# A change to a kernel

A Trainium2 kernel in Tile. Each change is traced through the code before it is run; then its result is given, and at the end why.

## The reference

~~~python
import math
import jax, jax.numpy as jnp
from jax import lax
import numpy as np
D_MODEL = 2048
BATCH = 1
SEQ = 1024
DEPTH = 1
HEAD_DIM = 64
N_Q_HEADS = D_MODEL // 128
N_KV_HEADS = 4
Q_PER_KV = N_Q_HEADS // N_KV_HEADS
ATTN_W = N_Q_HEADS * HEAD_DIM
KV_W = N_KV_HEADS * HEAD_DIM
WINDOW = 128
BLOCK = 128
SSM_W = D_MODEL // 2
GROUP = 16
N_GROUPS = SSM_W // GROUP
STATE = 64
IN_SIZES = (ATTN_W, KV_W, KV_W, ATTN_W, SSM_W, SSM_W, D_MODEL, D_MODEL)
IN_W = sum(IN_SIZES)
NORM_EPS = 1e-6
kernel_name = "hybrid_swa_sink_s5_gated_merge"
def rms_norm(x, w):
    xf = x.astype(jnp.float32)
    y = xf * lax.rsqrt(jnp.mean(xf * xf, axis=-1, keepdims=True) + NORM_EPS)
    return (y * w.astype(jnp.float32)).astype(x.dtype)
def sliding_window_attention(q, k, v, sinks):
    b, l = q.shape[0], q.shape[1]
    nb = l // BLOCK
    qb = q.reshape(b, nb, BLOCK, N_KV_HEADS, Q_PER_KV, HEAD_DIM)
    kb = k.reshape(b, nb, BLOCK, N_KV_HEADS, HEAD_DIM)
    vb = v.reshape(b, nb, BLOCK, N_KV_HEADS, HEAD_DIM)
    k_prev = jnp.concatenate([jnp.zeros_like(kb[:, :1]), kb[:, :-1]], axis=1)
    v_prev = jnp.concatenate([jnp.zeros_like(vb[:, :1]), vb[:, :-1]], axis=1)
    kk = jnp.concatenate([k_prev, kb], axis=2)
    vv = jnp.concatenate([v_prev, vb], axis=2)
    scale = 1.0 / math.sqrt(HEAD_DIM)
    scores = jnp.einsum('bnqgrd,bnsgd->bngrqs', qb, kk).astype(jnp.float32) * scale
    q_loc = jnp.arange(BLOCK)[:, None] + BLOCK
    k_loc = jnp.arange(2 * BLOCK)[None, :]
    diff = q_loc - k_loc
    k_abs = (jnp.arange(nb)[:, None, None] - 1) * BLOCK + k_loc[None]
    valid = (diff >= 0)[None] & (diff < WINDOW)[None] & (k_abs >= 0)
    scores = jnp.where(valid[None, :, None, None], scores, -1e30)
    sink = jnp.broadcast_to(
        sinks.astype(jnp.float32).reshape(1, 1, N_KV_HEADS, Q_PER_KV, 1, 1),
        scores.shape[:-1] + (1,))
    probs = jax.nn.softmax(jnp.concatenate([scores, sink], axis=-1), axis=-1)[..., :-1]
    out = jnp.einsum('bngrqs,bnsgd->bnqgrd', probs.astype(v.dtype), vv)
    return out.reshape(b, l, ATTN_W)
def s5_ssm(u, A_re, A_im, log_dt, B_re, B_im, C_re, C_im, D_skip):
    dt = jnp.exp(log_dt)[:, None]
    mag = jnp.exp(dt * A_re)
    ab_re = mag * jnp.cos(dt * A_im)
    ab_im = mag * jnp.sin(dt * A_im)
    num_re = ab_re - 1.0
    num_im = ab_im
    den = A_re * A_re + A_im * A_im
    cf_re = (num_re * A_re + num_im * A_im) / den
    cf_im = (num_im * A_re - num_re * A_im) / den
    bu_re = jnp.einsum('blgh,gph->blgp', u, B_re)
    bu_im = jnp.einsum('blgh,gph->blgp', u, B_im)
    b_re = cf_re * bu_re - cf_im * bu_im
    b_im = cf_re * bu_im + cf_im * bu_re
    a_re = jnp.broadcast_to(ab_re, b_re.shape)
    a_im = jnp.broadcast_to(ab_im, b_im.shape)
    def combine(e1, e2):
        a1r, a1i, b1r, b1i = e1
        a2r, a2i, b2r, b2i = e2
        return (a2r * a1r - a2i * a1i,
                a2r * a1i + a2i * a1r,
                a2r * b1r - a2i * b1i + b2r,
                a2r * b1i + a2i * b1r + b2i)
    _, _, s_re, s_im = lax.associative_scan(combine, (a_re, a_im, b_re, b_im), axis=1)
    y = (jnp.einsum('blgp,ghp->blgh', s_re, C_re)
         - jnp.einsum('blgp,ghp->blgh', s_im, C_im)
         + D_skip * u)
    return y
def setup_inputs(seed: int = 0) -> dict:
    key = jax.random.key(seed)
    ks = jax.random.split(key, 20)
    f32 = jnp.float32
    n = jnp.arange(STATE, dtype=f32)
    x = jax.random.normal(ks[0], (BATCH, SEQ, D_MODEL), f32)
    norm_w = 1.0 + 0.02 * jax.random.normal(ks[1], (D_MODEL,), f32)
    w_in = jax.random.normal(ks[2], (D_MODEL, IN_W), f32) * D_MODEL ** -0.5
    q_norm_w = 1.0 + 0.02 * jax.random.normal(ks[3], (HEAD_DIM,), f32)
    k_norm_w = 1.0 + 0.02 * jax.random.normal(ks[4], (HEAD_DIM,), f32)
    sinks = jax.random.normal(ks[5], (N_Q_HEADS,), f32)
    w_attn_proj = jax.random.normal(ks[6], (ATTN_W, D_MODEL), f32) * ATTN_W ** -0.5
    A_re = -0.5 + 0.01 * jax.random.normal(ks[7], (N_GROUPS, STATE), f32)
    A_im = math.pi * n[None, :] + 0.01 * jax.random.normal(ks[8], (N_GROUPS, STATE), f32)
    log_dt = jax.random.uniform(ks[9], (N_GROUPS,), f32, math.log(1e-3), math.log(1e-1))
    b_scale = (2.0 * GROUP) ** -0.5
    B_re = jax.random.normal(ks[10], (N_GROUPS, STATE, GROUP), f32) * b_scale
    B_im = jax.random.normal(ks[11], (N_GROUPS, STATE, GROUP), f32) * b_scale
    c_scale = (2.0 * STATE) ** -0.5
    C_re = jax.random.normal(ks[12], (N_GROUPS, GROUP, STATE), f32) * c_scale
    C_im = jax.random.normal(ks[13], (N_GROUPS, GROUP, STATE), f32) * c_scale
    D_skip = jax.random.normal(ks[14], (N_GROUPS, GROUP), f32)
    w_glu = jax.random.normal(ks[15], (SSM_W, 2 * SSM_W), f32) * SSM_W ** -0.5
    b_glu = 0.01 * jax.random.normal(ks[16], (2 * SSM_W,), f32)
    w_ssm_proj = jax.random.normal(ks[17], (SSM_W, D_MODEL), f32) * SSM_W ** -0.5
    w_out = jax.random.normal(ks[18], (D_MODEL, D_MODEL), f32) * D_MODEL ** -0.5
    return {"x": x, "norm_w": norm_w, "w_in": w_in, "q_norm_w": q_norm_w,
            "k_norm_w": k_norm_w, "sinks": sinks, "w_attn_proj": w_attn_proj,
            "A_re": A_re, "A_im": A_im, "log_dt": log_dt, "B_re": B_re, "B_im": B_im,
            "C_re": C_re, "C_im": C_im, "D_skip": D_skip, "w_glu": w_glu,
            "b_glu": b_glu, "w_ssm_proj": w_ssm_proj, "w_out": w_out}
def reference(x, norm_w, w_in, q_norm_w, k_norm_w, sinks, w_attn_proj, A_re, A_im,
              log_dt, B_re, B_im, C_re, C_im, D_skip, w_glu, b_glu, w_ssm_proj, w_out):
    b, l, _ = x.shape
    split_pts = list(np.cumsum(IN_SIZES)[:-1])
    f32 = jnp.float32
    for _layer in range(DEPTH):
        h = rms_norm(x, norm_w)
        proj = h @ w_in
        q, k, v, a_gate, u, z, g_a, g_s = jnp.split(proj, split_pts, axis=-1)
        q = rms_norm(q.reshape(b, l, N_Q_HEADS, HEAD_DIM), q_norm_w)
        k = rms_norm(k.reshape(b, l, N_KV_HEADS, HEAD_DIM), k_norm_w)
        v = v.reshape(b, l, N_KV_HEADS, HEAD_DIM)
        attn = sliding_window_attention(q, k, v, sinks)
        y_a = (attn * jax.nn.silu(a_gate)) @ w_attn_proj
        u_g = u.reshape(b, l, N_GROUPS, GROUP).astype(f32)
        y_ssm = s5_ssm(u_g, A_re.astype(f32), A_im.astype(f32), log_dt.astype(f32),
                       B_re.astype(f32), B_im.astype(f32), C_re.astype(f32),
                       C_im.astype(f32), D_skip.astype(f32))
        y_ssm = jax.nn.gelu(y_ssm.reshape(b, l, SSM_W)).astype(x.dtype)
        glu_a, glu_b = jnp.split(y_ssm @ w_glu + b_glu, 2, axis=-1)
        y_s = (glu_a * jax.nn.sigmoid(glu_b) * jax.nn.silu(z)) @ w_ssm_proj
        merged = jax.nn.sigmoid(g_a) * y_a + jax.nn.sigmoid(g_s) * y_s
        x = x + merged @ w_out
    return x
_drawn_inputs = setup_inputs
def setup_inputs(seed=0):
    import zlib
    import numpy as np
    out = dict(_drawn_inputs(seed))
    spreads = {}
    factors = {'norm_w': 8.0,
     'q_norm_w': 8.0,
     'k_norm_w': 8.0,
     'sinks': 120.986,
     'A_re': 64.0,
     'A_im': 64.0,
     'log_dt': 64.0,
     'B_re': 64.0,
     'B_im': 64.0,
     'C_re': 64.0,
     'C_im': 64.0,
     'b_glu': 56.206}
    for name, (base, spread) in spreads.items():
        noise = np.random.default_rng([zlib.crc32(name.encode()), seed]).standard_normal(out[name].shape)
        drawn = base * np.exp(spread * noise) if base else spread * noise
        out[name] = __import__('jax').numpy.asarray(drawn.astype(out[name].dtype))
    for name, factor in factors.items():
        out[name] = (out[name] * factor).astype(out[name].dtype)
    return out
~~~

## The kernel

This version passes the check below. Parts that the changes do not touch are left out, as marked.

~~~python
import math
from contextlib import ExitStack
import numpy as np
import concourse.bass as bass
import concourse.tile as tile
from concourse import mybir
F32 = mybir.dt.float32
F32R = mybir.dt.float32r
I32 = mybir.dt.int32
U32 = mybir.dt.uint32
AF = mybir.ActivationFunctionType
ALU = mybir.AluOpType
AX = mybir.AxisListType
PSUM = bass.MemoryType.PSUM
DRAM = bass.MemoryType.DRAM
D = 2048
T = 1024
TH = 512
KT = 16
KC = 8
NG = 64
GB = 16
NCH = 128
NEG = -1e30
MAGIC = 12582912.0
RSQ = 1597463007.0
def _build(nc, tc, I, OUT, ctx):
    V, S, G, PE = nc.vector, nc.scalar, nc.gpsimd, nc.tensor
    cp = ctx.enter_context(tc.tile_pool(name="c", bufs=1))
    wp = ctx.enter_context(tc.tile_pool(name="w", bufs=2))
    hp = ctx.enter_context(tc.tile_pool(name="h", bufs=16))
    sp = ctx.enter_context(tc.tile_pool(name="s", bufs=3))
    pm = ctx.enter_context(tc.tile_pool(name="pm", bufs=3, space=PSUM))
    dp = ctx.enter_context(tc.tile_pool(name="d", bufs=1, space=DRAM))
# ... lines 35 to 43 stand in the diff
    def const(name, shape, pool=cp):
        t = pool.tile(list(shape), F32, name="c_" + name, bufs=1)
        nc.gpsimd.dma_start(t, I[name])
        return t
    nw = cp.tile([128, KT], F32, name="nw")
    nc.scalar.dma_start(nw, I["nw"])
    def load_const_r(name, shape):
        raw = sp.tile(list(shape), F32, tag="ev", name="cr_" + name)
        nc.gpsimd.dma_start(raw, I[name])
        t = atp.tile(list(shape), F32R, name="c_" + name, bufs=1)
        V.tensor_copy(t, raw)
        return t
    rstd = [cp.tile([128, TH], F32, name=f"rstd{h}") for h in range(2)]
    def split(src, hi, lo, src2=None):
        S.copy(hi, src)
        V.tensor_tensor(lo, src if src2 is None else src2, hi.bitcast(F32), op=ALU.subtract)
    def rsqrt(y, s, t):
        yi = y.bitcast(I32)
        V.tensor_scalar(yi, s.bitcast(I32), 1, None, op0=ALU.logical_shift_right)
        V.tensor_scalar(yi, yi, -1.0, RSQ, op0=ALU.mult, op1=ALU.add)
        for _ in range(3):
            V.tensor_tensor(t, y, y, op=ALU.mult)
            V.scalar_tensor_tensor(t, t, -0.5, s, op0=ALU.mult, op1=ALU.mult)
            V.scalar_tensor_tensor(y, t, 1.5, y, op0=ALU.add, op1=ALU.mult)
    def load_x(kt, h, tag="x", q=None):
        t = sp.tile([128, TH], F32, tag=tag, bufs=2 if tag == "x" else 3, name="x")
        (q or nc.sync).dma_start(t, I["xT"][kt, :, h * TH:(h + 1) * TH])
        return t
    def load_w(src, parts=1, hi=None, lo=None):
        raw = wp.tile([128, KC, 128], F32, tag="raw", name="wraw")
        if hi is None:
            hi = wp.tile([128, KC, 128], F32R, tag="whi", name="whi")
            lo = wp.tile([128, KC, 128], F32R, tag="wlo", name="wlo")
        for i in range(parts):
            k = slice(i * KC // parts, (i + 1) * KC // parts)
            nc.sync.dma_start(raw[:, k], src[:, k])
            split(raw[:, k], hi[:, k], lo[:, k])
        return hi, lo
    def proj(srcs, rh, rl, done=None):
        if done is not None:
            return done
        ps = pm.tile([128, TH], F32, tag="m", name="ps")
        last = len(srcs) * KC - 1
        for ci, src in enumerate(srcs):
            with tc.high_priority():
                hi, lo = load_w(src)
            for kk in range(KC):
                kt = ci * KC + kk
                PE.matmul(ps, hi[:, kk, :], rh[kt], start=(kt == 0), stop=False)
                PE.matmul(ps, hi[:, kk, :], rl[kt], start=False, stop=False)
            for kk in range(KC):
                kt = ci * KC + kk
                PE.matmul(ps, lo[:, kk, :], rh[kt], start=False, stop=(kt == last))
            yield
        return ps
    def win(n):
        return [I["w_in"][n, :, c * KC:(c + 1) * KC, :] for c in range(2)]
    def hT_tiles():
        return ([hp.tile([128, TH], F32R, tag="hh", name="hh") for _ in range(KT)],
                [hp.tile([128, TH], F32R, tag="hl", name="hl") for _ in range(KT)])
    def build_raw(h):
        hh, hl = [], []
        for kt in range(KT):
            x = load_x(kt, h, tag="ld" if kt % 2 else "x")
            a = hp.tile([128, TH], F32R, tag="hh", name="hh")
            b = hp.tile([128, TH], F32R, tag="hl", name="hl")
            S.activation(a, x, AF.Identity, scale=nw[:, kt:kt + 1])
            V.scalar_tensor_tensor(b, x, nw[:, kt:kt + 1], a.bitcast(F32), op0=ALU.mult, op1=ALU.subtract)
            hh.append(a)
            hl.append(b)
        return hh, hl
    def build_h(h):
        hh, hl = [], []
        for kt in range(KT):
            x = load_x(kt, h, tag="ld" if kt % 2 else "x")
            a = hp.tile([128, TH], F32R, tag="hh", name="hh")
            b = hp.tile([128, TH], F32R, tag="hl", name="hl")
            t = sp.tile([128, TH], F32, tag="ev", name="hn")
            V.scalar_tensor_tensor(t, x, nw[:, kt:kt + 1], rstd[h], op0=ALU.mult, op1=ALU.mult)
            split(t, a, b)
            hh.append(a)
            hl.append(b)
        return hh, hl
    def stats_close(h, acc, ps):
        PE.matmul(ps, onesD, acc, start=True, stop=True)
        s = sp.tile([128, TH], F32, tag="ev", name="ms")
        V.tensor_scalar(s, ps, 1e-6, None, op0=ALU.add)
        t = sp.tile([128, TH], F32, tag="ev", name="nt")
        rsqrt(rstd[h], s, t)
    def sigmoids(n0, dst, hh, hl, scale, a, b):
        for n in range(a, b):
            ps = yield from proj(win(n0 + n), hh, hl)
            sg = sp.tile([128, TH], F32, tag="ev", name="sg")
            V.tensor_tensor(sg, ps, scale, op=ALU.mult)
            S.activation(sg, sg, AF.Sigmoid)
            nc.gpsimd.dma_start(dst[n], sg)
    def gate(n0, dst, hh, hl, scale, by=None):
        for n in range(8):
            ps = yield from proj(win(n0 + n), hh, hl)
            sg = sp.tile([128, TH], F32, tag="ev", name="sg")
            x = sp.tile([128, TH], F32, tag="ev", name="gx")
            V.tensor_tensor(x, ps, scale, op=ALU.mult)
            S.activation(sg, x, AF.Sigmoid)
            V.tensor_tensor(sg, x, sg, op=ALU.mult)
            if by is not None:
                o = sp.tile([128, TH], F32, tag="ld", name="go")
                nc.sync.dma_start(o, by[n])
                V.tensor_tensor(sg, sg, o, op=ALU.mult)
            nc.gpsimd.dma_start(dst[n], sg)
    def uproj(h, hh, hl, done=(), early=0):
        for n in range(8):
            ps = yield from proj(win(12 + n), hh, hl, done[n] if n < len(done) else None)
            if n < early:
                raw = b0.tile([128, TH], F32, tag="x0", bufs=10, name="ur")
                S.copy(raw, ps)
                ps = raw
            ut = sp.tile([128, 8, 64], F32, tag="ev", name="ut")
            src = ps.rearrange("p (c j) -> p j c", j=8)
            V.tensor_tensor(ut, src, rstd[h].rearrange("p (c j) -> p j c", j=8), op=ALU.mult)
            nc.gpsimd.dma_start(UD[n, :, :, 64 * h:64 * h + 64].rearrange("j p c -> p j c"), ut)
    b0 = tc.alloc_tile_pool(name="b0", bufs=1)
# ... lines 165 to 180 left out
        a = hp.tile([128, TH], F32R, tag="hh", name="hh")
        b = hp.tile([128, TH], F32R, tag="hl", name="hl")
        S.activation(a, x, AF.Identity, scale=nw[:, kt:kt + 1])
# ... lines 184 to 187 left out
    def first(kt, n):
        hi, lo = w[n, kt // KC]
# ... lines 190 to 205 left out
    bg = const("bg", (128, 16))
    ps = p0.tile([128, TH], F32, tag="st", bufs=2, name="ps_st")
# ... lines 208 to 215 left out
                sq = sp.tile([128, TH], F32, tag="ev", name="sq")
# ... lines 217 to 219 left out
        ps = p0.tile([128, TH], F32, tag="st", bufs=2, name="ps_st")
        stats_close(1, acc, ps)
    KH, KL, VT, QS, RQ = [None] * 2, [None] * 2, [None] * 2, {}, {}
    def evac(ps, out, h):
        V.tensor_tensor(out, ps, rstd[h], op=ALU.mult)
# ... lines 225 to 231 left out
    def kvq(h, hh, hl):
        KH[h] = atp.tile([128, 4, TH], F32R, tag="kh", name="kh")
        KL[h] = atp.tile([128, 2, TH], F32R, tag="kl", name="kl")
        VT[h] = atp.tile([128, 4, 4, 128], F32R, tag="vt", name="vt")
        for p in range(2):
# ... lines 237 to 243 left out
            s = sp.tile([128, TH], F32, tag="ev", name="ks")
            V.tensor_scalar(s, pk, 1e-6, None, op0=ALU.add)
            y = sp.tile([128, TH], F32, tag="ev", name="ky")
            t = sp.tile([128, TH], F32, tag="ev", name="kt")
# ... lines 248 to 251 left out
            e, o = KH[h][:, 2 * p, :], KH[h][:, 2 * p + 1, :]
            S.copy(e[0:64], kk[0:64])
            S.copy(e[64:128], kk[0:64])
            S.copy(o[64:128], kk[64:128])
            S.copy(o[0:64], kk[64:128])
            V.tensor_tensor(KL[h][0:64, p, :], kk[0:64], e[0:64].bitcast(F32), op=ALU.subtract)
            V.tensor_tensor(KL[h][64:128, p, :], kk[64:128], o[64:128].bitcast(F32), op=ALU.subtract)
        for p in range(2):
            ps = yield from proj(win(2 + p), hh, hl)
            vn = atp.tile([128, TH], F32, tag="wk", bufs=4, name="vn")
            evac(ps, vn, h)
            pv = pa.tile([128, 4, 128], F32, tag="aux", name="pvt")
            for b in range(4):
                PE.transpose(pv[:, b, :], vn[:, b * 128:(b + 1) * 128], ident)
            pv4 = pv.rearrange("t b (k d) -> t b k d", k=2)
            split(pv4, VT[h][:, :, 2 * p:2 * p + 2, 0:64], VT[h][:, :, 2 * p:2 * p + 2, 64:128])
        for p in range(2):
            for r in range(4):
                ps = yield from proj(win(4 + 4 * p + r), hh, hl)
# ... lines 271 to 273 left out
                if r == 0:
                    pq = pa.tile([128, TH], F32, tag="aux", name="pq")
                c0 = 128 - 2 * r
                PE.matmul(pq, sel[:, c0:c0 + 128], a, start=(r == 0), stop=False)
                PE.matmul(pq, sel[:, c0:c0 + 128], b, start=False, stop=(r == 3))
                e = atp.tile([128, TH], F32R, tag="qs", bufs=10, name="qe")
                o = atp.tile([128, TH], F32R, tag="qs", bufs=10, name="qo")
                S.activation(e[0:64], qn[0:64], AF.Identity, scale=w8[0:64, 0:1])
                S.activation(o[64:128], qn[64:128], AF.Identity, scale=w8[64:128, 0:1])
                V.scalar_tensor_tensor(e[64:128], qn[0:64], w8[0:64, 0:1], e[0:64].bitcast(F32),
                                       op0=ALU.mult, op1=ALU.subtract)
                V.scalar_tensor_tensor(o[0:64], qn[64:128], w8[64:128, 0:1], o[64:128].bitcast(F32),
                                       op0=ALU.mult, op1=ALU.subtract)
                QS[h, p, r, 0], QS[h, p, r, 1] = e, o
            sq = atp.tile([8, TH], F32, tag="rqs", bufs=1, name="rqs")
            S.copy(sq, pq[0:8])
            pt = pa.tile([128, 4, 128], F32, tag="aux", name="prq")
            for b in range(4):
                PE.transpose(pt[:, b, 0:8], sq[:, b * 128:(b + 1) * 128], ident[0:8, 0:8])
            s = atp.tile([128, 4, 8], F32, tag="rs", bufs=2, name="rs")
            V.tensor_scalar(s, pt[:, :, 0:8], 1e-6, None, op0=ALU.add)
# ... lines 295 to 297 left out
            RQ[h, p] = y
    def attention(h):
        for p in range(2):
            for b in range(4):
                ao = atp.tile([128, 4, 128], F32, tag="ao", name="ao")
                for e in range(2):
                    yield from attention_block(h, p, b, e, ao)
                nc.gpsimd.dma_start(
                    AOD[h][4 * p:4 * p + 4, :, b * 128:(b + 1) * 128].rearrange("r c t -> c r t"), ao)
    def attention_block(h, p, b, e, ao):
        kv = 2 * p + e
        prev = (h, b - 1) if b else (h - 1, 3)
# ... lines 310 to 327 stand in the diff
        else:
            S.copy(sc, psc[:, :, 0:128])
        V.copy_predicated(sc, maskq.unsqueeze(1).to_broadcast([128, 4, 128]), psc[:, :, 128:256])
        m4 = atp.tile([128, 4], F32, tag="m4", name="m4")
        V.reduce_max(m4, sc, axis=AX.X)
        rq = RQ[h, p].rearrange("t b (r e) -> t b e r", e=2)[:, b, e, :]
        V.scalar_tensor_tensor(m4, m4, -1.0, rq, op0=ALU.mult, op1=ALU.mult)
        V.tensor_tensor(m4, m4, nsk[:, 4 * kv:4 * kv + 4], op=ALU.min)
        yield
        den = atp.tile([128, 4], F32, tag="den", name="den")
        es = atp.tile([128, 4], F32, tag="es", name="es")
        V.tensor_tensor(es, m4, sk[:, 4 * kv:4 * kv + 4], op=ALU.add)
        for r in range(4):
            S.activation(sc[:, r, :], sc[:, r, :], AF.Exp, bias=m4[:, r:r + 1],
                         scale=RQ[h, p][:, b, 2 * r + e:2 * r + e + 1], accum_out=den[:, r:r + 1])
        S.activation(es, es, AF.Exp)
        V.tensor_tensor(den, den, es, op=ALU.add)
        V.reciprocal(den, den)
        V.tensor_tensor(sc, sc, den.unsqueeze(2).to_broadcast([128, 4, 128]), op=ALU.mult)
        yield
        pt = pa.tile([128, 4, 128], F32, tag="pt", name="pt")
        for r in range(4):
            PE.transpose(pt[:, r, :], sc[:, r, :], ident)
        ph = atp.tile([128, 4, 128], F32R, tag="ph", bufs=1, name="ph")
        pl = atp.tile([128, 4, 128], F32R, tag="pl", bufs=1, name="pl")
        split(pt, ph, pl)
        parts = []
        for m, (hv, bv) in ((mct, (h, b)), (mpt, prev)):
# ... lines 356 to 358 left out
            a = atp.tile([128, 4, 128], F32R, tag="pa", bufs=2, name="pa")
            G.tensor_tensor(a, ph.bitcast(F32), mb, op=ALU.mult)
            c = atp.tile([128, 4, 128], F32R, tag="pb", bufs=2, name="pb")
            G.tensor_tensor(c, pl.bitcast(F32), mb, op=ALU.mult)
            parts.append((VT[hv][:, bv, kv, :], a, c))
        yield
        po = pa.tile([128, TH], F32, tag="pv", name="po")
        for n, (v, a, c) in enumerate(parts):
            PE.matmul(po, v, a, start=(n == 0), stop=False)
        for n, (v, a, c) in enumerate(parts):
            PE.matmul(po, v, c, start=False, stop=(n == len(parts) - 1))
        ol = atp.tile([64, TH], F32, tag="ol", bufs=1, name="ol")
        S.copy(ol, po[64:128])
        V.tensor_tensor(ao[z:z + 64], po[0:64].rearrange("d (r t) -> d r t", r=4),
                        ol.rearrange("d (r t) -> d r t", r=4), op=ALU.add)
        yield
    def ctable(bp, tt, eng, p1, p2, g0, ng):
        shp = [128, ng, 9, 16]
        ct = bp.tile([128, 8, 9, 16], F32, tag="ct", bufs=2, name="ct")
        u = bp.tile([128, 8, 9, 16], F32, tag="ctu", bufs=1, name="ctu")
        c1 = bp.tile([128, ng, 16], F32, tag="c1", bufs=2, name="c1")
        c2 = bp.tile([128, ng, 16], F32, tag="c2", bufs=2, name="c2")
        nc.sync.dma_start(c1, I["sC1"][:, g0:g0 + ng, :])
        nc.sync.dma_start(c2, I["sC2"][:, g0:g0 + ng, :])
        cb = lambda c: c.unsqueeze(2).to_broadcast(shp)
        pb = lambda q: q.rearrange("p k g -> p g k")[:, g0:g0 + ng, :].unsqueeze(3).to_broadcast(shp)
# ... lines 385 to 388 left out
    def ssm_prep(bp, pp):
        def tl(shape, tag, bufs=1, dt=F32, name=None):
            return bp.tile(list(shape), dt, tag=tag, bufs=bufs, name=name or tag)
# ... lines 392 to 400 left out
        mul, add, sub = ALU.mult, ALU.add, ALU.subtract
        N = 128
        tmp = tl((128, 16, N), "tmp")
        ar, ai, ld, t0, t1, t2, t3, dt, mag, th, sn, cs, z, cr, ci = (tmp[:, n, :] for n in range(15))
# ... lines 405 to 463 left out
        V.tensor_scalar(k1, ti, 1, None, op0=ALU.bitwise_and)
# ... lines 465 to 467 left out
        V.tensor_scalar(k2, ti, 2, None, op0=ALU.bitwise_and)
# ... lines 469 to 471 left out
        V.tensor_scalar(ti, ti, 1, None, op0=ALU.add)
        V.tensor_scalar(k2, ti, 2, None, op0=ALU.bitwise_and)
# ... lines 474 to 476 left out
        pr, pi = tl((128, 9, N), "pr"), tl((128, 9, N), "pi")
# ... lines 478 to 528 left out
        al, be = tl((128, 9, NG), "al"), tl((128, 9, NG), "be")
# ... lines 530 to 547 left out
        for bt in range(4):
            ks = tl((16, GB, 8, 16), "ks")
            for q in range(GB // 8):
                g0 = bt * GB + q * 8
                ct = ctable(bp, tt, V, p1, p2, g0, 8)
                for qq in range(2):
                    pk = pp.tile([128, 4, 128], F32, tag="pa", bufs=2, name="pk")
# ... lines 555 to 564 left out
    def ssm(bp, pp):
        def tl(shape, tag, bufs=1, dt=F32, name=None):
            return bp.tile(list(shape), dt, tag=tag, bufs=bufs, name=name or tag)
# ... lines 568 to 576 left out
        mul, add, sub = ALU.mult, ALU.add, ALU.subtract
        p1, p2, al, be = (tl((128, 9, NG), n) for n in ("p1", "p2", "al", "be"))
        for n, t in enumerate((p1, p2, al, be)):
            nc.sync.dma_start(t, PTD[n])
        for bt in range(4):
# ... lines 582 to 588 left out
            for q in range(2):
                g0 = gs + q * 8
# ... lines 591 to 599 left out
                tt(bm[:, :, 0, :], w[0], w[2], mul, G)
                tt(u, w[1], w[3], mul, G)
                tt(bm[:, :, 0, :], bm[:, :, 0, :], u, sub, G)
                tt(bm[:, :, 1, :], w[0], w[3], mul, G)
                tt(u, w[1], w[2], mul, G)
                tt(bm[:, :, 1, :], bm[:, :, 1, :], u, add, G)
                for qq in range(2):
                    px = pp.tile([128, 4, 128], F32, tag="pa", bufs=2, name="px")
                    for g in range(4):
                        gg = qq * 4 + g
                        PE.matmul(px[:, g, :], bm[:, gg, :, :].rearrange("p a b -> p (a b)"),
                                  uq[:, q * 8 + gg, :], start=True, stop=True)
                    S.copy(X[:, q * 8 + qq * 4:q * 8 + qq * 4 + 4, 1:NCH + 1], px)
                yield
            X4 = X[:, :, 1:NCH + 1].rearrange("p g (s k) -> p g s k", k=8)
# ... lines 615 to 627 left out
            for k in range(1, 8):
                bc = lambda x: x[:, 1, gs:gs + GB].unsqueeze(2).to_broadcast([128, GB, 16])
                step(X4[:, :, :, k], X4[:, :, :, k - 1], bc(al), bc(be), (GB, 16))
                yield
            for s in range(1, 16):
                step(X4[:, :, s, 7], X4[:, :, s - 1, 7], al[:, 8, gs:gs + GB], be[:, 8, gs:gs + GB], (GB,))
                if s % 4 == 3:
                    yield
            for q in range(2):
                shp = [128, 8, 15, 7]
                gl = slice(q * 8, q * 8 + 8)
                bc = lambda x: x.rearrange("p k g -> p g k")[:, gs + q * 8:gs + q * 8 + 8, 1:8] \
                    .unsqueeze(2).to_broadcast(shp)
                step(X4[:, gl, 1:16, 0:7], X4[:, gl, 0:15, 7:8].to_broadcast(shp), bc(al), bc(be), shp[1:])
                yield
            tz = tl((128, GB, 128), "tz", 1)
            for j in range(8):
                nc.sync.dma_start(tz[16 * j:16 * j + 16], KD[:, gs:gs + GB, 128 - 16 * j:256 - 16 * j])
            for q in range(2):
                ct = ctable(bp, tt, G, p1, p2, gs + q * 8, 8)
                yt = tl((128, 8, NCH), "yt", 1)
                for qq in range(2):
                    py = pp.tile([128, 4, 128], F32, tag="pb", bufs=2, name="py")
                    for g in range(4):
                        gg = q * 8 + qq * 4 + g
                        PE.matmul(py[:, g, :], tz[:, gg, :], uq[:, gg, :], start=True, stop=False)
                        PE.matmul(py[:, g, :],
                                  ct[:, qq * 4 + g, 1:9, :].rearrange("p k h -> p (k h)"),
                                  X[:, gg, 0:NCH], start=False, stop=True)
# ... lines 657 to 742 stand in the diff
            s[1] += s[2]
            while s[1] >= 1:
                s[1] -= 1
                if next(s[0], sides) is sides:
                    sides.remove(s)
                    break
    def spawn(gen, rate):
        sides.append([gen, 0.0, rate])
    def drain():
        for s in list(sides):
            for _ in s[0]:
                pass
        sides.clear()
    def drive(gen):
        while True:
            try:
                next(gen)
            except StopIteration as e:
                return e.value
            pull()
    spawn(stats1(), 1.0)
    spawn(ssm_prep(b0, p0), 1.0)
    drive(uproj(0, hh0, hl0, done, 4))
    drive(gate(20, ZD[0], hh0, hl0, rstd[0]))
    drain()
    p0.release()
    b0.release()
    atp = tc.alloc_tile_pool(name="at", bufs=2)
    pa = tc.alloc_tile_pool(name="pa", bufs=1, space=PSUM)
# ... lines 772 to 774 left out
    nc.gpsimd.dma_start(maskq, I["maskq"])
    qw = const("qw", (128, 1), atp)
    kw = const("kw", (128, 1), atp)
    sk = const("sk", (128, 16), atp)
    blk = load_const_r("blk", (128, 128))
    sel = load_const_r("sel", (128, 256))
    w8 = atp.tile([128, 1], F32, name="w8", bufs=1)
    V.tensor_scalar(w8, qw, 0.125, None, op0=ALU.mult)
    nsk = atp.tile([128, 16], F32, name="nsk", bufs=1)
    V.tensor_scalar(nsk, sk, -1.0, None, op0=ALU.mult)
    drive(kvq(0, hh0, hl0))
    spawn(attention(0), 2.2)
    hh, hl = build_raw(1)
    drive(uproj(1, hh, hl))
    drive(kvq(1, hh, hl))
# ... lines 790 to 819 stand in the diff
    f = np.float32
    off = np.cumsum([0, 1024, 256, 256, 1024, 1024, 1024, 2048, 2048])
    ar = np.arange
    heads = [4 * (2 * p + e) + r for p in range(2) for r in range(4) for e in range(2)]
    hc = np.concatenate([ar(64 * h, 64 * h + 64) for h in heads])
    uc = ar(1024).reshape(8, 8, 16).transpose(0, 2, 1).reshape(-1)
    cols = np.concatenate([off[1] + ar(256), off[2] + ar(256), off[0] + hc, off[4] + uc,
                           off[5] + ar(1024), off[3] + hc, off[6] + ar(2048), off[7] + ar(2048)])
    def tiles(w):
        k, n = w.shape
        return cc(w.reshape(k // 128, 128, n // 128, 128).transpose(2, 1, 0, 3))
    o = {}
    o["xT"] = cc(A["x"][0].T).reshape(KT, 128, T)
    o["w_in"] = tiles(A["w_in"][:, cols])
    o["w_attn"] = tiles(A["w_attn_proj"][hc])
    o["w_glu"] = tiles(A["w_glu"])
    o["w_ssm"] = tiles(A["w_ssm_proj"])
    o["w_out"] = tiles(A["w_out"])
# ... lines 838 to 841 left out
    o["bg"] = cc(A["b_glu"].reshape(16, 128).T)
# ... lines 843 to 863 left out
def _program(shapes):
    import concourse.bacc as bacc
    nc = bacc.Bacc("TRN2", target_bir_lowering=False, num_devices=1)
    I = {n: nc.dram_tensor(n, s, mybir.dt.from_np(d), kind="ExternalInput").ap() for n, (s, d) in shapes.items()}
    out = nc.dram_tensor("out", (KT, 128, T), F32, kind="ExternalOutput").ap()
    with tile.TileContext(nc, schedule_with_timeline_sim=True) as tc, ExitStack() as ctx:
        _build(nc, tc, I, out, ctx)
    nc.compile()
    return nc
def kernel(**inputs):
    from concourse.bass_utils import run_bass_kernel_spmd
# ... lines 875 to 879 left out
~~~

## The check

Each version is built for the chip and then run in the instruction-level simulator with its race detector on. The run must end, and the outputs must be finite and agree with the reference within bounds. A version can fail by a data race, a semaphore race, a deadlock, NaN or inf, wrong values, a read of memory that it has not written, or a refusal by the build. The simulator fills memory that was never written with NaN and refuses most reads of bytes that still belong to an earlier tile. Tile gives a tile its slot at its first write; tiles of one tag take their slots in the order in which the code first writes them, while other ready work may be reordered; a deadlock over slots is found when the kernel is built. The race detector takes semaphore waits and drains, with what follows from them, as order. Queue order serves between TensorE's matmuls and transposes, except in the row-tile case below; on another engine it does not order a compute instruction's write after an earlier compute instruction's read, whatever the distance. It also counts as data races, when nothing orders them, two engines on one PSUM bank and 32-partition quadrant, reads included; two matmuls from different row tiles of one tiling mode into one bank and quadrant; and two Pool instructions in which different Q7 cores both read or both write the same 16 partitions, the cores being counted from each operand's start partition. A wait on an engine's compute instruction covers its earlier compute instructions. Most reads of SBUF or PSUM bytes last written under another tensor's name are refused, padding included.

## Change 1, to the kernel above

~~~diff
--- before.py
+++ after.py
@@ -35,9 +35,15 @@
     AOD = [dp.tile([8, 128, TH], F32, name=f"aod{h}") for h in range(2)]
     AGD = [dp.tile([8, 128, TH], F32, name=f"agd{h}") for h in range(2)]
     ZD = [dp.tile([8, 128, TH], F32, name=f"zd{h}") for h in range(2)]
-    GD = dp.tile([16, 128, TH], F32, name="gd")
+    GD = [dp.tile([16, 128, TH], F32, name=f"gd{h}") for h in range(2)]
+    GSD = [dp.tile([16, 128, TH], F32, name=f"gsd{h}") for h in range(2)]
+    PD = [dp.tile([16, 128, TH], F32, name=f"pd{h}") for h in range(2)]
+    SD = [dp.tile([8, 128, TH], F32, name=f"sd{h}") for h in range(2)]
+    MD = [dp.tile([16, 128, TH], F32, name=f"md{h}") for h in range(2)]
+    CBD = {n: dp.tile([4, k, 128, TH], F32, name="cb" + n) for n, k in (("y", 4), ("a", 4), ("s", 4), ("m", 8))}
+    QD = [dp.tile([8, 128, TH], F32, name=f"qd{n}") for n in range(3)]
     UD = dp.tile([8, 8, 128, NCH], F32, name="ud")
-    YD = dp.tile([NG * 16, 8, NCH], F32, name="yd")
+    YD = dp.tile([2, NG * 16, 8, 64], F32, name="yd")
     PWD = dp.tile([2, 8, NG, 64], F32, name="pwd")
     PTD = dp.tile([4, 128, 9, NG], F32, name="ptd")
     KD = dp.tile([16, NG, 256], F32, name="kd")
@@ -310,18 +316,18 @@
         first = prev[0] < 0
         psc = pa.tile([128, 4, 256], F32, tag="sc", name="psc")
         z = 64 * e
+        spans = [(slice(0, 256), h, slice((b - 1) * 128, (b + 1) * 128))] if b else [(slice(128, 256), h, slice(0, 128))]
+        if not b and not first:
+            spans.append((slice(0, 128), prev[0], slice(384, 512)))
+        qb = [QS[h, p, r, e][:, b * 128:(b + 1) * 128] for r in range(4)]
         for r in range(4):
-            q = QS[h, p, r, e]
-            qb = q[:, b * 128:(b + 1) * 128]
-            if b:
-                spans = [(psc[:, r, :], h, slice((b - 1) * 128, (b + 1) * 128))]
-            else:
-                spans = [(psc[:, r, 128:256], h, slice(0, 128))]
-                if not first:
-                    spans.append((psc[:, r, 0:128], prev[0], slice(384, 512)))
-            for out, hk, ks in spans:
-                PE.matmul(out, qb, KH[hk][:, kv, ks], start=True, stop=False)
-                PE.matmul(out, qb[z:z + 64], KL[hk][z:z + 64, p, ks], start=False, stop=True)
+            for n, (cs, hk, ks) in enumerate(spans):
+                PE.matmul(psc[:, r, cs], qb[r], KH[hk][:, kv, ks], start=(r % 2 == 0 and n == 0), stop=False,
+                          skip_group_check=True)
+        for r in range(4):
+            for n, (cs, hk, ks) in enumerate(spans):
+                PE.matmul(psc[:, r, cs], qb[r][z:z + 64], KL[hk][z:z + 64, p, ks], start=False,
+                          stop=(r % 2 == 1 and n == len(spans) - 1), skip_group_check=True)
         sc = atp.tile([128, 4, 128], F32, tag="scs", name="scs")
         if first:
             V.memset(sc, NEG)
@@ -657,86 +663,278 @@
                     S.activation(yt[:, qq * 4:qq * 4 + 4, :], py, AF.Gelu_apprx_tanh)
                 g0 = gs + q * 8
                 for i in range(8):
-                    nc.sync.dma_start(YD[g0 * 16:(g0 + 8) * 16, i, :].rearrange("(g h) c -> h g c", h=16),
-                                      yt[16 * i:16 * i + 16])
+                    for s in range(2):
+                        nc.sync.dma_start(YD[s, g0 * 16:(g0 + 8) * 16, i, :].rearrange("(g h) c -> h g c", h=16),
+                                          yt[16 * i:16 * i + 16, :, 64 * s:64 * s + 64])
                 yield
-    def g2(name):
-        return gp.tile([128, TH], F32R, tag="g", name=name)
-    def a_tile(h, n, ah, al):
-        o = sp.tile([128, TH], F32, tag="ld", name="ao")
-        nc.sync.dma_start(o, AGD[h][n])
-        if h:
-            w = sp.tile([128, TH], F32, tag="ld", name="ag")
-            nc.sync.dma_start(w, AOD[h][n])
-            V.tensor_tensor(o, o, w, op=ALU.mult)
-        a, b = g2("ah"), g2("al")
-        split(o, a, b)
-        ah.append(a)
-        al.append(b)
-    def y_tile(h, n, yh, yl):
-        y = sp.tile([128, 8, 64], F32, tag="ld", name="y")
-        nc.sync.dma_start(y, YD[n * 128:(n + 1) * 128, :, 64 * h:64 * h + 64])
-        a, b = g2("yh"), g2("yl")
-        S.copy(a.rearrange("p (c i) -> p i c", i=8), y)
-        V.tensor_tensor(b.rearrange("p (c i) -> p i c", i=8), y,
-                        a.bitcast(F32).rearrange("p (c i) -> p i c", i=8), op=ALU.subtract)
-        yh.append(a)
-        yl.append(b)
-    def tail(h, gp, hh, hl, ah, al):
-        part, yh, yl = [], [], []
-        for n in range(16):
-            if h:
-                ps = yield from proj(win(36 + n), hh, hl)
-                sg = sp.tile([128, TH], F32, tag="ev", name="sga")
-                S.activation(sg, ps, AF.Sigmoid)
+    ADD, SUB, MUL = ALU.add, ALU.subtract, ALU.mult
+    IN_G = {4: (1, 6, 2), 8: (1, 5, 4)}
+    def unit(q, nk):
+        p, t = (gp, "g") if q in IN_G[nk] else (hp, "h")
+        return tuple(p.tile([128, TH], F32R, tag=t + x, name=f"q{q}{x}") for x in "hl")
+    def load_ops(ops, src, nk, order):
+        for q in order:
+            ops[q] = []
+            for k in range(nk):
+                t = sp.tile([128, TH], F32, tag="x", bufs=2, name="op")
+                nc.sync.dma_start(t, src(q, k))
+                a, b = unit(q, nk)
+                split(t, a, b)
+                ops[q].append((a, b))
+                if k % 2:
+                    yield
+    def sums(b11, b12, b21, b22, dst, k, tile):
+        d1, t2, d7, d4 = (tile(n) for n in ("d1", "t2", "d7", "d4"))
+        G.tensor_tensor(d1, b11, b12, op=SUB)
+        G.tensor_tensor(t2, d1, b22, op=ADD)
+        V.tensor_tensor(d7, b12, b22, op=SUB)
+        V.tensor_tensor(d4, b21, t2, op=SUB)
+        for n, t in enumerate((d1, t2, d7, d4)):
+            nc.sync.dma_start(dst[n, k], t)
+    def combos(B, dst, nk):
+        ct = lambda n: cbp.tile([128, TH], F32, tag="cb", bufs=5, name="cb_" + n)
+        for k in range(nk):
+            b = [ct("b") for _ in range(4)]
+            for n, t in enumerate(b):
+                nc.sync.dma_start(t, B(n // 2, n % 2, k))
+            b11, b12, b21, b22 = b
+            d7 = ct("d7")
+            V.tensor_tensor(d7, b12, b22, op=SUB)
+            G.tensor_tensor(b12, b11, b12, op=SUB)
+            G.tensor_tensor(b22, b12, b22, op=ADD)
+            V.tensor_tensor(b21, b21, b22, op=SUB)
+            for n, t in enumerate((b12, b22, d7, b21)):
+                nc.sync.dma_start(dst[n, k], t)
+            yield
+    def source(B, dst):
+        at = {1: (0, 0), 2: (1, 0), 3: (1, 1)}
+        cn = {5: 0, 6: 1, 7: 2, 4: 3}
+        return lambda q, k: B(*at[q], k) if q in at else dst[cn[q], k]
+    ring = [0, 0]
+    def wring():
+        ring[0] += 1
+        p = cbp if ring[0] % 3 == 0 else wp
+        return [p.tile([128, KC, 128], F32R, tag=t, bufs=1 if p is cbp else 2, name=t) for t in ("whi", "wlo")]
+    def rring(src):
+        ring[1] += 1
+        p = cbp if ring[1] % 2 == 0 else wp
+        t = p.tile([128, KC, 128], F32, tag="raw", bufs=2, name="wraw")
+        nc.sync.dma_start(t, src)
+        return t
+    def wsum():
+        return cbp.tile([128, KC, 128], F32, tag="ws", bufs=2, name="ws")
+    def wsplit(src, n=KC):
+        hi, lo = wring()
+        split(src, hi[:, 0:n], lo[:, 0:n])
+        return hi, lo
+    def wadd(o, a, b):
+        G.tensor_tensor(o, a, b, op=ADD)
+    def product(ps, w, c0, rhs, first=True, last=True):
+        hi, lo = w
+        n = len(rhs)
+        for k, (rh, rl) in enumerate(rhs):
+            PE.matmul(ps, hi[:, c0 + k, :], rh, start=(first and k == 0), stop=False, skip_group_check=True)
+            PE.matmul(ps, hi[:, c0 + k, :], rl, start=False, stop=False, skip_group_check=True)
+        for k, (rh, rl) in enumerate(rhs):
+            PE.matmul(ps, lo[:, c0 + k, :], rh, start=False, stop=(last and k == n - 1), skip_group_check=True)
+    def bank(n):
+        p, t = ((pm, "m"), (p3, "n"))[n]
+        return p.tile([128, TH], F32, tag=t, name="ps" + t)
+    def pt(name):
+        return cbp.tile([128, TH], F32, tag="pr", bufs=4, name=name)
+    def et(name):
+        return sp.tile([128, TH], F32, tag="ev", name=name)
+    def ld(src, name):
+        t = sp.tile([128, TH], F32, tag="ld", name=name)
+        nc.sync.dma_start(t, src)
+        return t
+    def four(w, na, nb, ops, use):
+        with tc.high_priority(offset=200):
+            ra, rb = rring(w[na]), rring(w[nb])
+            w1, w2 = wsum(), wsum()
+            t1 = wsplit(ra)
+        x = bank(0)
+        product(x, t1, 0, ops[1])
+        a = pt("qa")
+        S.copy(a, x)
+        yield
+        with tc.high_priority(offset=200):
+            wadd(w1[:, 4:8], rb[:, 0:4], rb[:, 4:8])
+            wadd(w1[:, 0:4], ra[:, 0:4], w1[:, 4:8])
+            t2 = wsplit(w1)
+        y = bank(1)
+        product(y, t2, 0, ops[6])
+        b = pt("qb")
+        V.tensor_tensor(b, a, y, op=SUB)
+        yield
+        product(x, t1, 4, ops[2], first=False)
+        use("11", x, None, None)
+        yield
+        y = bank(1)
+        product(y, t2, 4, ops[5])
+        e = pt("qe")
+        V.tensor_tensor(e, y, b, op=ADD)
+        yield
+        with tc.high_priority(offset=200):
+            wadd(w2[:, 0:4], ra[:, 0:4], rb[:, 0:4])
+            wadd(w2[:, 4:8], ra[:, 4:8], w1[:, 0:4])
+            t3 = wsplit(w2)
+        z = bank(0)
+        product(z, t3, 0, ops[7])
+        use("22", z, SUB, e)
+        yield
+        y = bank(1)
+        product(y, t3, 4, ops[3])
+        use("12", y, ADD, e)
+        yield
+        with tc.high_priority(offset=200):
+            t4 = wsplit(rb[:, 4:8], 4)
+        product(z, t4, 0, ops[4], first=False)
+        use("21", z, SUB, b)
+        yield
+    def glu(j, ops):
+        got = {}
+        def use(at, ps, op, other):
+            h = int(at[1]) - 1
+            if at[0] == "2":
+                t = gp.tile([128, TH], F32, tag="mt", bufs=4, name="sgb")
+                V.tensor_tensor(t, ps, other, op=op)
+                S.activation(t, t, AF.Sigmoid, bias=bg[:, 8 + j:9 + j])
             else:
-                sg = sp.tile([128, TH], F32, tag="x", bufs=2, name="sga")
-                nc.sync.dma_start(sg, GD[n])
-            ps = yield from proj([I["w_attn"][n]], ah, al)
-            t = gp.tile([128, TH], F32, tag="g", name="part")
-            V.tensor_tensor(t, ps, sg, op=ALU.mult)
-            part.append(t)
-            if n >= 8:
-                y_tile(h, n - 8, yh, yl)
-        sh, sl = [], []
-        for n in range(8):
-            ps = yield from proj([I["w_glu"][8 + n]], yh, yl)
-            sg = sp.tile([128, TH], F32, tag="ev", name="sgb")
-            S.activation(sg, ps, AF.Sigmoid, bias=bg[:, 8 + n:9 + n])
-            ps = yield from proj([I["w_glu"][n]], yh, yl)
-            V.scalar_tensor_tensor(sg, ps, bg[:, n:n + 1], sg, op0=ALU.add, op1=ALU.mult)
-            z = sp.tile([128, TH], F32, tag="ld", name="z")
-            nc.sync.dma_start(z, ZD[h][n])
-            V.tensor_tensor(sg, sg, z, op=ALU.mult)
-            a, b = g2("sh"), g2("sl")
-            split(sg, a, b)
-            sh.append(a)
-            sl.append(b)
-        mh, ml = [], []
-        for n in range(16):
-            ps = yield from proj(win(52 + n), hh, hl)
-            sg = sp.tile([128, TH], F32, tag="ev", name="sgs")
-            if h:
-                S.activation(sg, ps, AF.Sigmoid)
+                t = gp.tile([128, TH], F32, tag="mt", bufs=4, name="ga")
+                if op is None:
+                    S.activation(t, ps, AF.Identity, bias=bg[:, j:j + 1])
+                else:
+                    V.scalar_tensor_tensor(t, ps, bg[:, j:j + 1], other, op0=ADD, op1=op)
+            got[at] = t
+            if len(got) >= 2 and ("1" + at[1]) in got and ("2" + at[1]) in got:
+                g, s = got["1" + at[1]], got["2" + at[1]]
+                z = ld(ZD[h][j], "z")
+                V.tensor_tensor(g, g, s, op=MUL)
+                o = et("s")
+                G.tensor_tensor(o.rearrange("p (c i) -> p i c", i=8), g.rearrange("p (i c) -> p i c", i=8),
+                                z.rearrange("p (c i) -> p i c", i=8), op=MUL)
+                nc.sync.dma_start(SD[h][j], o)
+        yield from four(I["w_glu"], j, 8 + j, ops, use)
+    def att_out(j, ops):
+        def use(at, ps, op, other):
+            h, n = int(at[1]) - 1, j + 8 * (int(at[0]) - 1)
+            g = ld(GD[h][n], "sga")
+            if op is not None:
+                t = et("ya")
+                V.tensor_tensor(t, ps, other, op=op)
+                G.tensor_tensor(t, t, g, op=MUL)
             else:
-                V.tensor_tensor(sg, ps, rstd[0], op=ALU.mult)
-                S.activation(sg, sg, AF.Sigmoid)
-            ps = yield from proj([I["w_ssm"][n]], sh, sl)
-            V.tensor_tensor(sg, ps, sg, op=ALU.mult)
-            V.tensor_tensor(sg, sg, part[n], op=ALU.add)
-            a, b = g2("mh"), g2("ml")
-            split(sg, a, b)
-            mh.append(a)
-            ml.append(b)
-        return mh, ml
-    def outp(h, mh, ml, ahead=None):
-        for n in range(16):
-            if ahead and 4 <= n < 12:
-                a_tile(1, n - 4, *ahead)
-            ps = yield from proj([I["w_out"][n, :, c * KC:(c + 1) * KC, :] for c in range(2)], mh, ml)
-            x = load_x(n, h, tag="ld")
-            V.tensor_tensor(x, ps, x, op=ALU.add)
-            nc.sync.dma_start(OUT[n, :, h * TH:(h + 1) * TH], x)
+                t = et("ya")
+                V.tensor_tensor(t, ps, g, op=MUL)
+            nc.sync.dma_start(PD[h][n], t)
+        yield from four(I["w_attn"], j, 8 + j, ops, use)
+    def ssm_out(j, ops):
+        got = {}
+        def use(at, ps, op, other):
+            h, n = int(at[1]) - 1, j + 8 * (int(at[0]) - 1)
+            g = ld(GSD[h][n], "sgs")
+            t = gp.tile([128, TH], F32, tag="mt", bufs=4, name="mt")
+            if op is not None:
+                V.tensor_tensor(t, ps, other, op=op)
+                V.tensor_tensor(t, t, g, op=MUL)
+            else:
+                V.tensor_tensor(t, ps, g, op=MUL)
+            p = ld(PD[h][n], "pa")
+            G.tensor_tensor(t, t, p, op=ADD)
+            got[at] = t
+            if at != "12":
+                nc.sync.dma_start(MD[h][n], t)
+            if len(got) == 4:
+                d7 = et("d7")
+                m11, m12, m21, m22 = (got[k] for k in ("11", "12", "21", "22"))
+                V.tensor_tensor(d7, m12, m22, op=SUB)
+                G.tensor_tensor(m12, m11, m12, op=SUB)
+                G.tensor_tensor(m22, m12, m22, op=ADD)
+                V.tensor_tensor(m21, m21, m22, op=SUB)
+                for i, v in enumerate((m12, m22, d7, m21)):
+                    nc.sync.dma_start(CBD["m"][i, j], v)
+        yield from four(I["w_ssm"], j, 8 + j, ops, use)
+    def wout(n, c):
+        return I["w_out"][n, :, c * KC:(c + 1) * KC, :]
+    def finish_out(ps, op, other, n, h):
+        x = ld(I["xT"][n, :, h * TH:(h + 1) * TH], "x")
+        if op is not None:
+            t = et("o")
+            V.tensor_tensor(t, ps, other, op=op)
+            G.tensor_tensor(x, t, x, op=ADD)
+        else:
+            V.tensor_tensor(x, ps, x, op=ADD)
+        nc.sync.dma_start(OUT[n, :, h * TH:(h + 1) * TH], x)
+    def out1(ops):
+        for i in range(0, 8, 2):
+            xs, w2 = [], []
+            for j in (i, i + 1):
+                with tc.high_priority(offset=200):
+                    t = wsplit(rring(wout(j, 0)))
+                x = bank(0)
+                product(x, t, 0, ops[1])
+                a = pt("qa")
+                S.copy(a, x)
+                nc.sync.dma_start(QD[0][j], a)
+                xs.append(x)
+                yield
+            for j, x in zip((i, i + 1), xs):
+                with tc.high_priority(offset=200):
+                    t = wsplit(rring(wout(j, 1)))
+                product(x, t, 0, ops[2], first=False)
+                finish_out(x, None, None, j, 0)
+                yield
+    def out2(ops):
+        for j in range(8):
+            a = ld(QD[0][j], "qa")
+            with tc.high_priority(offset=200):
+                r1, r2, r3 = rring(wout(8 + j, 0)), rring(wout(8 + j, 1)), rring(wout(j, 0))
+                w1, w2 = wsum(), wsum()
+                wadd(w1, r1, r2)
+                wadd(w2, r3, w1)
+                t = wsplit(w2)
+            y = bank(1)
+            product(y, t, 0, ops[6])
+            b = pt("qb")
+            V.tensor_tensor(b, a, y, op=SUB)
+            nc.sync.dma_start(QD[1][j], b)
+            yield
+            with tc.high_priority(offset=200):
+                t = wsplit(w1)
+            y = bank(1)
+            product(y, t, 0, ops[5])
+            e = pt("qe")
+            V.tensor_tensor(e, y, b, op=ADD)
+            nc.sync.dma_start(QD[2][j], e)
+            yield
+    def out3(ops):
+        for j in range(8):
+            e = ld(QD[2][j], "qe")
+            with tc.high_priority(offset=200):
+                r1, r2 = rring(wout(j, 0)), rring(wout(8 + j, 0))
+                w1, w2 = wsum(), wsum()
+                wadd(w1, r1, r2)
+                r3, r4 = rring(wout(8 + j, 1)), rring(wout(j, 1))
+                t = wsplit(w1)
+            z = bank(0)
+            product(z, t, 0, ops[7])
+            finish_out(z, SUB, e, 8 + j, 1)
+            yield
+            with tc.high_priority(offset=200):
+                wadd(w2, r3, r4)
+                wadd(w2, w2, w1)
+                t = wsplit(w2)
+            y = bank(1)
+            product(y, t, 0, ops[3])
+            finish_out(y, ADD, e, j, 1)
+            yield
+            with tc.high_priority(offset=200):
+                t = wsplit(r3)
+            b = ld(QD[1][j], "qb")
+            product(z, t, 0, ops[4], first=False)
+            finish_out(z, SUB, b, 8 + j, 0)
+            yield
     sides = []
     def pull():
         for s in list(sides):
@@ -790,30 +988,58 @@
     drain()
     spawn(attention(1), 2.2)
     drive(gate(20, ZD[1], hh, hl, rstd[1]))
-    drive(gate(28, AGD[1], hh, hl, rstd[1]))
+    drive(sigmoids(36, GD[1], hh, hl, rstd[1], 0, 8))
     drain()
     pa.release()
     atp.release()
-    hh, hl = build_raw(0)
     bp = tc.alloc_tile_pool(name="b", bufs=1)
     pp = tc.alloc_tile_pool(name="pp", bufs=1, space=PSUM)
-    spawn(ssm(bp, pp), 1.8)
+    spawn(ssm(bp, pp), 0.8)
+    drive(sigmoids(36, GD[1], hh, hl, rstd[1], 8, 16))
+    drive(gate(28, AGD[1], hh, hl, rstd[1], AOD[1]))
+    drive(sigmoids(52, GSD[1], hh, hl, rstd[1], 0, 16))
+    hh, hl = build_raw(0)
     drive(gate(28, AGD[0], hh, hl, rstd[0], AOD[0]))
-    drive(sigmoids(36, GD, hh, hl, rstd[0], 0, 12))
+    drive(sigmoids(36, GD[0], hh, hl, rstd[0], 0, 16))
     drain()
     pp.release()
     bp.release()
-    gp = ctx.enter_context(tc.tile_pool(name="g", bufs=49))
-    ah, al = [], []
-    for n in range(8):
-        a_tile(0, n, ah, al)
-    drive(sigmoids(36, GD, hh, hl, rstd[0], 12, 16))
-    mh, ml = drive(tail(0, gp, hh, hl, ah, al))
-    hh, hl = build_h(1)
-    ah, al = [], []
-    drive(outp(0, mh, ml, (ah, al)))
-    mh, ml = drive(tail(1, gp, hh, hl, ah, al))
-    drive(outp(1, mh, ml))
+    cbp = ctx.enter_context(tc.tile_pool(name="cb", bufs=1))
+    gp = ctx.enter_context(tc.tile_pool(name="g", bufs=12))
+    p3 = ctx.enter_context(tc.tile_pool(name="p3", bufs=5, space=PSUM))
+    By = lambda i, h, k: YD[h, (4 * i + k) * 128:(4 * i + k + 1) * 128].rearrange("p i c -> p (i c)")
+    Ba = lambda i, h, k: AGD[h][4 * i + k]
+    Bs = lambda i, h, k: SD[h][4 * i + k]
+    Bm = lambda i, h, k: MD[h][8 * i + k]
+    ORDER = (1, 6, 2, 5, 7, 3, 4)
+    oy, oa, os_, om = {}, {}, {}, {}
+    spawn(combos(By, CBD["y"], 4), 0.5)
+    drive(sigmoids(52, GSD[0], hh, hl, rstd[0], 0, 8))
+    drain()
+    spawn(load_ops(oy, source(By, CBD["y"]), 4, ORDER), 0.5)
+    spawn(combos(Ba, CBD["a"], 4), 0.3)
+    drive(sigmoids(52, GSD[0], hh, hl, rstd[0], 8, 16))
+    drain()
+    def stage(f, ops, nxt=None):
+        for j in range(8):
+            if j == 7 and nxt is not None:
+                spawn(nxt, 2.0)
+            drive(f(j, ops))
+    stage(glu, oy, load_ops(oa, source(Ba, CBD["a"]), 4, ORDER))
+    drain()
+    spawn(combos(Bs, CBD["s"], 4), 0.2)
+    stage(att_out, oa, load_ops(os_, source(Bs, CBD["s"]), 4, ORDER))
+    drain()
+    sm = source(Bm, CBD["m"])
+    stage(ssm_out, os_, load_ops(om, sm, 8, (1, 2)))
+    drain()
+    spawn(load_ops(om, sm, 8, (6, 5)), 0.5)
+    drive(out1(om))
+    drain()
+    spawn(load_ops(om, sm, 8, (7, 3, 4)), 0.8)
+    drive(out2(om))
+    drain()
+    drive(out3(om))
 def _layout(inputs):
     A = {k: np.asarray(v) for k, v in inputs.items()}
     cc = np.ascontiguousarray
~~~

### Trace

1. The hunks, in diff order.
 - DRAM tiles: `GD` becomes two tiles. `GSD`, `PD`, `SD`, `MD`, `CBD` and `QD` are new. `YD` becomes `[2, 1024, 8, 64]`.
 - `attention_block`: all `KH` matmuls now come before all `KL` matmuls. `start` is set on r = 0 and 2 with n = 0, over the two banks of `psc`.
 - `ssm`: each store of `yt` is split into two half stores.
 - `tail`, `outp`, `a_tile` and `y_tile` are removed. `unit`, `load_ops`, `combos`, `four`, `glu`, `att_out`, `ssm_out` and `out1` to `out3` are added. They use tags `gh`, `gl`, `mt`, `cb`, `pr`, `ws`, `raw`, `whi`, `wlo` and PSUM tags `m`, `n`.
 - The driver is reordered, with new pools `cb`, `g`, `p3` and a helper `stage`.

2. Attention scores. `psc` is 4 x 256 fp32, which is two banks: r = 0, 1 in one and r = 2, 3 in the other. Does r = 1 without `start` add to stale data? The r = 0, n = 0 matmul has `start` and clears the written bits of the whole bank, which the Trainium skill's PSUM page gives as the zero region. The r = 1 write then finds clear bits and overwrites. At b = 0, h = 1 the second span (0:128) of r = 0 also finds clear bits. At h = 0, b = 0 only 128:256 is written; there `V.memset(sc, NEG)` covers 0:128, and `S.copy(sc, psc[:, :, 0:128])` stands under `else`. The `KL` matmuls add where the bits are set. `z` is fixed within a block, so only one 64-row tile occurs there. This closes at `start=(r % 2 == 0 and n == 0)`.

3. `YD`. A store for i, s moves `yt[16i:16i+16, :, 64s:64s+64]`, shape 16 x 8 x 64, into a view h, g, c of the same shape. `By` reads `YD[h, rows]` as `(i c)`, so GLU columns are i*64 + c. Is the token order restored? In `glu`, `g` is viewed as `"p (i c) -> p i c"`, while `z` and `o` are viewed as `"p (c i) -> p i c"`. `SD` is therefore in natural order.

4. The seven-product algebra. `combos` stores D1 = B11-B12, T2 = D1+B22, D7 = B12-B22 and D4 = B21-T2 at indices 0 to 3, and `cn` maps 5, 6, 7, 4 to them.
 - b = A11·B11 - (A11+A21+A22)·T2.
 - e = (A21+A22)·D1 + b = A11·B12 - (A11+A21+A22)·B22.
 - C12 = (A11+A12+A21+A22)·B22 + e = A11·B12 + A12·B22.
 - C22 = (A11+A21)·D7 - e = A21·B12 + A22·B22.
 - C21 = (A11+A21)·D7 + A22·D4 - b = A21·B11 + A22·B21.
 All hold. `x` and `z` are read between products and then extended with `first=False`. Their bits stay set, since no other matmul with `start` enters that bank while the tile lives.

5. Space at the end, per partition. The old `g` pool took 49 x 2 = 98 KiB. The new `g` pool takes 24 x 2 + 4 x 2 = 56 KiB. `cb` takes 5 x 2 + 4 + 4 + 2 x 4 + 2 x 4 + 4 x 2 = 42 KiB. The sum is again 98 KiB, and the other pools open there are unchanged. PSUM holds `m` with 3 banks and `n` with 5, which makes 8.

6. Engine legality. The new Pool operands (`wadd`, the `b` tiles, `t`, `g`, `z`, `x`) are SBUF tiles. PSUM operands go to Vector or Scalar, one per instruction. The DMAs touch only SBUF and DRAM.

7. Slots of the operand sets. With nk = 4, q = 1, 6, 2 give 12 units in `gh`/`gl` (12 slots) and q = 5, 7, 3, 4 give 16 units in `hh`/`hl` (16 slots). `load_ops(oy, ...)` runs beside `sigmoids(52, GSD[0], ..., 8, 16)`: 16 pulls at 0.5 give 8 steps, so the last two steps ask for `hh` slots still read by n = 15. Does that close a cycle? The blocked splits hold only `x` tiles, and the sigmoids use `raw`, `whi`, `wlo`, `m` and `ev`. Other ready work can pass them, so no cycle is printed.

8. Who writes what `load_ops` reads? For `oa`, `AGD` and `CBD["a"]` are complete at the `drain()` before `stage(glu, ...)`. For `os_`, `SD` is complete after `glu`. `combos(Bs)` at 0.2 needs about 25 pulls, and 7 x 7 = 49 pass before j = 7. Both close.

9. For `om`, the call is `stage(ssm_out, os_, load_ops(om, sm, 8, (1, 2)))`. The source for q = 1 is `B(0, 0, k)`, which is `MD[0][k]`, and for q = 2 it is `MD[0][8 + k]`. The writer is `nc.sync.dma_start(MD[h][n], t)` inside `ssm_out`, the same stage. `MD[0][7]` is written only at j = 7, at "11". `MD[0][15]` is written only at j = 7, at "21". Does the spawn come early enough to read them first?

10. By hand: at j = 7, `spawn(nxt, 2.0)` runs before `drive(f(j, ops))`. `load_ops` yields after each odd k, and each pull advances it two steps.
 - `four` reaches yield 1, after `S.copy(a, x)`. The pull reads `MD[0][0..3]`.
 - `four` reaches yield 2, after b. The pull reads `MD[0][4..7]`.
 - `four` resumes, and only now `use("11", x, None, None)` traces the write of `MD[0][7]`.
 - The pull after yield 3 reads `MD[0][8..11]`, and the pull after yield 4 reads `MD[0][12..15]`.
 - `use("21", ...)`, in the seventh segment, traces the write of `MD[0][15]`.
 Both reads stand before the only writes of those bytes.

11. Can scheduling rescue this? Dependencies follow the order of the code, so the load has no earlier writer to wait for and the later store is held behind the load. The load of `MD[0][7]` needs slots freed by j = 7's first two products, not by "11", so no deadlock comes in front. Because the store is ordered after the load, no race is needed either. The load takes DRAM bytes that nothing has written, filled with NaN. If nothing stops the load, `split(t, a, b)` carries them into `om[1][7]`, and `product(x, t, 0, ops[1])` in `out1` would spread them to the output.

12. The remaining stages. `om` (6, 5) and (7, 3, 4) are spawned after `drain()`, with `MD` and `CBD["m"]` complete. `QD` is written in `out1` and `out2` before the stage that reads it.

13. Weighing. The algebra, banks, layouts and space close. The load of `MD[0][7]`, and later of `MD[0][15]`, before its first write holds on every schedule. The forecast is a read of never-written DRAM, whose visible sign may be NaN.

Verdict before the run: it reads memory that it has not written, or goes out of bounds (chance of passing: 4 in 100).

### Result

The version produced NaN or inf.

~~~text
NonfiniteError: md0_86 has 65536 nan elements, 100%
~~~

## Trying a fix

Steps 9 to 11 found it. `md0_86` is `MD[0]`, and its 65536 NaN elements, 100%, match one 128 x 512 slab that `load_ops(om, sm, 8, (1, 2))` reads before its store is traced. The loads must follow all eight `ssm_out` calls yet precede `out1`.

~~~diff
--- before.py
+++ after.py
@@ -1032,5 +1032,6 @@
     drain()
     sm = source(Bm, CBD["m"])
-    stage(ssm_out, os_, load_ops(om, sm, 8, (1, 2)))
+    stage(ssm_out, os_)
+    spawn(load_ops(om, sm, 8, (1, 2)), 2.0)
     drain()
     spawn(load_ops(om, sm, 8, (6, 5)), 0.5)
~~~

The existing `drain()` now traces all 16 loads after `MD[0][7]` and `MD[0][15]` are stored, and before `out1`. Each load therefore waits for its writer. The 8 + 8 units fit the 12 and 16 slots once `os_` is finished, and no space is added. The other two `stage` prefetches read complete sources. Remaining risks are a changed schedule meeting a slot cycle in `out2`, or a value error that the NaN hid in the three output stages. Chance of passing: 87 in 100.

The patched version passed the check.

The run passed: the patch cures the fault in the simulator; the patched version was not run on a chip. It gives up tracing the operand loads inside the last `ssm_out` trip. "The loads must follow all eight `ssm_out` calls" is too broad: only the loads of `MD[0][7]` and `MD[0][15]` have their stores in the last call (at "11" and at "21"), while the other 14 have their stores traced by j = 6.

## Why change 1 failed

The deciding rule comes from the code and the check. A load traced before its writer gets no dependency on it, and in the simulator unwritten memory holds NaN.

A chip would be harmed too (not run): the load takes whatever the DRAM held, and the store comes too late for `om`. The kernel before the change had no `MD`; it kept `mh` and `ml` in SBUF and built them before `outp`.

The trace in hindsight. Steps 9 and 10 decided it: they named the writer of `MD[0][7]` and `MD[0][15]` and placed both loads before it in code order. Step 11 rightly found that the k = 7 load waits only for slots freed by the first two products of j = 7, so no deadlock came first. Recounted: 98 KiB against 56 + 42 KiB, 49 pulls before j = 7, and seven segments in `four`.

The patched version keeps the layouts, the algebra, the `psc` order and the early `hh` requests of step 7. Its pass of the check settles the doubts about deadlock, space and values. Step 7 had closed its doubt on the scheduler's freedom to reorder, partly an inference.

To carry over. When a generator that loads a DRAM buffer is spawned while the code that fills it is still being traced, step both generators yield by yield and check that each slice's store is traced before its load.
